# A change to a kernel

A Trainium2 kernel in Tile. Each change is traced through the code before it is run; then its result is given, and at the end why.

## The inputs

From the reference program:

~~~python
D_MODEL = 1024
BATCH = 1
SEQ = 512
DEPTH = 1
N_META = 16
ATT_HEADS = 4
ATT_HEAD_DIM = 64
ATT_V_DIM = 2 * ATT_HEAD_DIM
REC_HEADS = 4
REC_DK = 128
REC_DV = 128
ATT_WIDTH = ATT_HEADS * ATT_V_DIM
REC_WIDTH = REC_HEADS * REC_DV
MIX_WIDTH = ATT_WIDTH + REC_WIDTH
COL_SIZES = (
    ATT_HEADS * 2 * ATT_HEAD_DIM,
    ATT_HEADS * 2 * ATT_HEAD_DIM,
    ATT_WIDTH,
    REC_HEADS * REC_DK,
    REC_HEADS * REC_DK,
    REC_WIDTH,
    REC_WIDTH,
)
IN_COLS = sum(COL_SIZES)
SPLIT_POINTS = tuple(int(v) for v in np.cumsum(COL_SIZES)[:-1])
Q_BLOCK = 128
REC_CHUNK = 64
ROPE_THETA = 10000.0
PEER_HEADS = 8
PEER_QUERY_DIM = 256
N_KEYS = 128
N_EXPERTS = N_KEYS * N_KEYS
PEER_TOPK = 16
PEER_BLOCK = 128
EPS = 1e-6
DEPTH_2 = 4
N_MIXERS = 3
EXPAND = 2
D_INNER = EXPAND * D_MODEL
POOL_WINDOWS = (2, 4, 8, 16)
N_POOL_GROUPS = len(POOL_WINDOWS)
POOL_GROUP = D_INNER // N_POOL_GROUPS
CONV_WIDTH = 3
N_HEADS = 16
QK_NOPE_DIM = 128
QK_ROPE_DIM = 64
Q_LORA_RANK = 384
def setup_inputs(seed=0):
    out = dict(first_inputs(seed))
    for name, value in second_inputs(seed + 1).items():
        if name != "x":
            out[name + "_2"] = value
    return out
def setup_inputs(seed=0):
    import zlib
    import numpy as np
    out = dict(_drawn_inputs(seed))
    spreads = {}
    factors = {'diff_lambda_k2': 4.173,
     'pool_norm_2': 2.777,
     'pool_scale_2': 3.941,
     'conv_norm_2': 2.79,
     'mla_norm_2': 8.0,
     'mla_q_norm_2': 8.0,
     'mla_kv_norm_2': 8.0,
     'final_norm_2': 2.795}
    for name, (base, spread) in spreads.items():
        noise = np.random.default_rng([zlib.crc32(name.encode()), seed]).standard_normal(out[name].shape)
        drawn = base * np.exp(spread * noise) if base else spread * noise
        out[name] = __import__('jax').numpy.asarray(drawn.astype(out[name].dtype))
    for name, factor in factors.items():
        out[name] = (out[name] * factor).astype(out[name].dtype)
    return out
~~~

## The kernel

This version passes the check below. Parts that the changes do not touch are left out, as marked.

~~~python
import math
from contextlib import ExitStack
import numpy as np
import concourse.bass as bass
import concourse.tile as tile
from concourse import mybir
from concourse._compat import with_exitstack
F32 = mybir.dt.float32
F32R = mybir.dt.float32r
F16 = mybir.dt.float16
U32 = mybir.dt.uint32
U16 = mybir.dt.uint16
I32 = mybir.dt.int32
AF = mybir.ActivationFunctionType
OP = mybir.AluOpType
AX = mybir.AxisListType
PSUM = bass.MemoryType.PSUM
DRAM = bass.MemoryType.DRAM
NM = 16
S = 512
T = NM + S
D = 1024
KT = D // 128
H1 = 4
HD = 64
NH2 = 16
EPS = 1e-6
LAM_INIT = 0.8 - 0.6 * math.exp(-0.3 * 0)
ATT_SCALE2 = (128 + 64) ** -0.5
NEG = -1e30
GSCALE = 2.0 ** 14
MAGIC = 12582912.0
SHIFT = 18.0
FILL = 1.8
SIDE = 3.5
WINDOWS = (2, 4, 8, 16)
# ... lines 37 to 42 left out
CST_COLS = _n
# ... lines 44 to 50 left out
VEC_COLS = _n
SEGS = []
# ... lines 53 to 56 left out
NCAND = _o + 8
@with_exitstack
def tile_model(ctx: ExitStack, tc: tile.TileContext, xT, cst, vec, pos, w_in, w_tok, w_out, w_q, subk,
# ... lines 60 to 63 left out
    cp = ctx.enter_context(tc.tile_pool(name="cp", bufs=1))
    hp = ctx.enter_context(tc.tile_pool(name="hp", bufs=1))
    wp = ctx.enter_context(tc.tile_pool(name="wp", bufs=4))
    xp = ctx.enter_context(tc.tile_pool(name="xp", bufs=KT))
    np_ = ctx.enter_context(tc.tile_pool(name="np", bufs=1))
    pm = ctx.enter_context(tc.tile_pool(name="pm", bufs=8, space=PSUM))
    cs = cp.tile([128, CST_COLS - 2 * T - 8 * 128], F32, name="cs")
    vc = cp.tile([128, VEC_COLS], F32, name="vc")
    c0 = _c["perm"][0]
    def ccol(name):
        o, w = _c[name]
        if o > _c["lev"][0]:
            o -= 8 * 128
        return cs[:, o - c0:o - c0 + w]
    def vcol(name, i=0, n=1):
        o, w = _v[name]
        return vc[:, o + i:o + i + n]
    H = hp.tile([128, KT, T], F32, name="H")
# ... lines 82 to 88 left out
    ident = cp.tile([128, 128], F32, name="ident")
# ... lines 90 to 92 left out
    ones = cp.tile([128, 128], F32, name="ones")
    gpsimd.memset(ones, 1.0)
    mhalf = cp.tile([128, 64], F32, name="mhalf")
    gpsimd.memset(mhalf, -0.5)
    def ptile():
        return pm.tile([128, 512], F32, name="mm")
    def load_w(src, n=1024, pool=None, bufs=None):
        pool = pool or wp
        raw = wp.tile([128, 1024], F32, name="wraw", bufs=3)
        sync.dma_start(raw[:, :n], src)
        hi = pool.tile([128, 1024], F32R, name="whi", bufs=bufs)
        scalar.copy(hi[:, :n], raw[:, :n])
        lo = pool.tile([128, 1024], F32R, name="wlo", bufs=bufs)
        vector.tensor_sub(lo[:, :n], raw[:, :n], hi[:, :n].bitcast(F32))
        return hi, lo
    def mm3(ps, sh, sl, mh, ml, start, stop):
        tensor.matmul(ps, sh, mh, start=start, stop=False)
        tensor.matmul(ps, sh, ml, start=False, stop=False)
        tensor.matmul(ps, sl, mh, start=False, stop=stop)
    def mm_steps(ps, w, off, x, stride=128):
        hi, lo = w
        us = 3 * x[0][0].shape[1] / 2400.0
        for k, (xh, xl) in enumerate(x):
            o = off + k * stride
            mm3(ps, hi[:, o:o + 128], lo[:, o:o + 128], xh, xl, k == 0, k == len(x) - 1)
            yield us
    def mm_tile(*args, **kw):
        for _ in mm_steps(*args, **kw):
            pass
    def rstd(ss, n, scale):
        p = ss.shape[0]
        t = np_.tile([128, 32], F32, name="rs_t", bufs=2)
        vector.tensor_scalar(t[:p, :n], ss, scale, EPS, op0=OP.mult, op1=OP.add)
        r = np_.tile([128, 32], F32, name="rs_r", bufs=3)
        gpsimd.tensor_tensor(r[:p, :n], t[:p, :n], mhalf[:p, :n], op=OP.pow)
        return r
    def bcast_cols(ps, r, c, n=4, off=0):
        for t in range(n):
            tensor.matmul(ps[:, off + t * 128:off + (t + 1) * 128],
                          r[:, c + t:c + t + 1].to_broadcast([128, 128]), ident, start=True, stop=True)
    def sumsq(tiles):
        acc = None
        n = tiles[0].shape[1]
        for t in tiles:
            sq = np_.tile([128, T], F32, name="sq", bufs=2)
# ... lines 138 to 140 left out
            else:
                a2 = np_.tile([128, T], F32, name="acc", bufs=2)
# ... lines 143 to 145 left out
    def norm_r(tiles, width):
        acc = sumsq(tiles)
        ss = ptile()
        for t in range(4):
            tensor.matmul(ss[:, t:t + 1], acc[:, t * 128:(t + 1) * 128], ones[:, 0:1], start=True, stop=True)
        r = rstd(ss[:, 0:4], 4, 1.0 / width)
        pb = ptile()
        bcast_cols(pb, r, 0)
        rb = np_.tile([128, T], F32, name="rb", bufs=2)
        scalar.copy(rb[:, :512], pb)
        return r, rb[:, :512]
    def split(x32, n=512, tagp="x", pool=None, bufs=None):
        pool = pool or xp
        hi = pool.tile([128, T if tagp == "x" else n], F32R, name=tagp + "h", bufs=bufs)
        lo = pool.tile([128, T if tagp == "x" else n], F32R, name=tagp + "l", bufs=bufs)
        scalar.copy(hi[:, :n], x32)
        vector.tensor_sub(lo[:, :n], x32, hi[:, :n].bitcast(F32))
        return hi[:, :n], lo[:, :n]
    def split_scaled(src, wc, n=512):
        hi = xp.tile([128, T], F32R, name="xh")
        lo = xp.tile([128, T], F32R, name="xl")
        scalar.activation(hi[:, :n], src, AF.Copy, scale=wc)
        vector.scalar_tensor_tensor(lo[:, :n], src, wc, hi[:, :n].bitcast(F32), op0=OP.mult, op1=OP.subtract)
        return hi[:, :n], lo[:, :n]
    def out_steps(wsrc, parts):
        for dp in range(4):
            w = load_w(wsrc[dp])
            for e in range(2):
                ps = ptile()
                yield from mm_steps(ps, w, e * 512, parts)
                vector.tensor_tensor(h[2 * dp + e], h[2 * dp + e], ps, op=OP.add)
    def accumulate_out(wsrc, parts):
        for _ in out_steps(wsrc, parts):
            pass
    def finish(tiles):
        for t in range(KT):
            sync.dma_start(out[t], tiles[t])
    def token_mix():
        with tc.tile_pool(name="b1", bufs=1, reuse_waits="tile") as bp:
            def at(name="a"):
                return bp.tile([128, T], F32, name="a", bufs=20)
            cossin = bp.tile([128, 2 * T], F32, name="cossin")
            sync.dma_start(cossin, cst[:, 0:2 * T])
            levf = bp.tile([128, 8 * 128], F32, name="AT", bufs=2)
            sync.dma_start(levf, cst[:, l0:l0 + 8 * 128])
            cos, sin = cossin[:, :T], cossin[:, T:]
            lev = bp.tile([128, 8, 128], U16, name="lev")
            vector.tensor_copy(lev, levf.rearrange("p (a b) -> p a b", a=8))
            def small_exp(x, n):
                e = bp.tile([128, 16], F32, name="se", bufs=2)
                scalar.activation(e[:, :n], x, AF.Sigmoid)
                scalar.activation(e[:, 8:8 + n], x, AF.Sigmoid, scale=-1.0)
                vector.reciprocal(e[:, 8:8 + n], e[:, 8:8 + n])
                vector.tensor_tensor(x, e[:, :n], e[:, 8:8 + n], op=OP.mult)
            sm = bp.tile([128, 40], F32, name="sm")
# ... lines 201 to 228 left out
            rt = bp.tile([128, 16], F32, name="rt")
            gpsimd.memset(rt, 0.0)
            vector.tensor_scalar(rt[:NM, 5:6], ss[:NM, 0:1], 1.0 / D, EPS, op0=OP.mult, op1=OP.add)
            vector.tensor_scalar(rt[:, 6:10], ss[:, 1:5], 1.0 / D, EPS, op0=OP.mult, op1=OP.add)
            gpsimd.tensor_tensor(rt[:NM, 0:1], rt[:NM, 5:6], mhalf[:NM, 0:1], op=OP.pow)
            gpsimd.tensor_tensor(rt[:, 1:5], rt[:, 6:10], mhalf[:, 0:4], op=OP.pow)
            rq8 = bp.tile([128, 4], F32, name="rq8")
            vector.tensor_scalar(rq8, rt[:, 1:5], HD ** -0.5, None, op0=OP.mult)
            rq8n = bp.tile([128, 4], F32, name="rq8n")
            vector.tensor_scalar(rq8n, rt[:, 1:5], -(HD ** -0.5), None, op0=OP.mult)
            rb = bp.tile([128, T], F32, name="rb1")
            pb = ptile()
            tensor.matmul(pb[:, 0:NM], rt[:, 0:1].to_broadcast([128, 128]), ident[:, 0:NM], start=True, stop=True)
            scalar.copy(rb[:, 0:NM], pb[:, 0:NM])
            pb = ptile()
            bcast_cols(pb, rt, 1)
            scalar.copy(rb[:, NM:], pb)
            def proj_real(c, x=xs):
                w = load_w(w_in[c])
                ps = ptile()
                mm_tile(ps, w, 0, [(a[:, NM:], b[:, NM:]) for a, b in xs])
                return ps
            def proj_all(c):
                w = load_w(w_in[c])
                res = []
                for s in range(2):
                    ps = ptile()
                    sl = slice(264 * s, 264 * (s + 1))
                    mm_tile(ps[:, :264], w, 0, [(a[:, sl], b[:, sl]) for a, b in xs])
                    res.append((ps[:, :264], sl))
                return res
            def proj_tok(i):
                v = bp.tile([128, 5, 512], F32, name="vt", bufs=2)
                ws = [load_w(w_tok[i, k2]) for k2 in range(4)]
                for t in range(5):
                    ps = ptile()
                    m = NM if t == 0 else 128
                    sl = slice(0, NM) if t == 0 else slice(NM + (t - 1) * 128, NM + t * 128)
                    for kt in range(KT):
                        hi, lo = ws[kt // 2]
                        wsl = slice((kt % 2) * 512, (kt % 2) * 512 + 512)
                        mm3(ps[:m], xs[kt][0][:, sl], xs[kt][1][:, sl], hi[:, wsl], lo[:, wsl],
                            kt == 0, kt == KT - 1)
                    scalar.activation(v[:m, t], ps[:m], AF.Copy, scale=rt[:m, t:t + 1])
                return v
            def rec_proj(hd):
                kf, f, q = at(), at(), at()
                for ps, sl in proj_all(16 + hd):
                    vector.tensor_tensor(f[:, sl], ps, rb[:, sl], op=OP.mult)
                scalar.activation(f, f, AF.Sigmoid)
                vector.tensor_scalar(f, f, omlb[:, hd:hd + 1], lb[:, hd:hd + 1], op0=OP.mult, op1=OP.add)
                vector.tensor_scalar(kf, f, -1.0, 1.0, op0=OP.mult, op1=OP.add)
                ps = proj_real(12 + hd)
                silu_to(q[:, :512], ps, rb[:, NM:])
                return kf, f, q
            def silu_to(dst, ps, rbs):
                vector.tensor_tensor(dst, ps, rbs, op=OP.mult)
                sg = at()
                scalar.activation(sg[:, :512], dst, AF.Sigmoid)
                gpsimd.tensor_tensor(dst, dst, sg[:, :512], op=OP.mult)
            def pairs_of(t, b):
                return t.rearrange("p (n two b) -> p n two b", two=2, b=b)
            def rec_head(hd, kf, f, q):
                AT = bp.tile([128, 4, 512], F32, name="AT", bufs=2)
                ATm = bp.tile([NM, 512], F32, name="ATm", bufs=2)
                qv = q[:, :512]
                tiles = [slice(NM + j * 128, NM + (j + 1) * 128) for j in range(4)]
                pd = ptile()
                for j in range(4):
# ... lines 298 to 306 left out
                while b < 512:
# ... lines 308 to 337 left out
                    if b < 256:
                        nt = bp.tile([128, T // 2], F32, name="tot", bufs=4)
# ... lines 340 to 344 left out
                pl = ptile()
                tensor.matmul(pl[:NM], kf[:, :NM], qv, start=True, stop=True)
                scalar.copy(ATm, pl[:NM])
                yield
                po = ptile()
                vs = slice(hd * 128, (hd + 1) * 128)
                tensor.matmul(po, vr[:NM, 0, vs], ATm, start=True, stop=False)
                for j in range(4):
                    tensor.matmul(po[:, j * 128:], vr[:, j + 1, vs], AT[:, j, :512 - j * 128], start=False, stop=j == 3)
                yield from head_norm(4 + hd, po, vcol("recn", hd))
            def rope(ps, sl, dst, dsl, mul_r):
                n = sl.stop - sl.start
                raw = at()
                if mul_r:
                    vector.tensor_tensor(raw[:, :n], ps, rb[:, sl], op=OP.mult)
                else:
                    scalar.copy(raw[:, :n], ps)
                pr = ptile()
                tensor.matmul(pr[:, :n], ccol("perm"), raw[:, :n], start=True, stop=True)
                t1 = at()
                vector.tensor_tensor(t1[:, :n], pr[:, :n], sin[:, sl], op=OP.mult)
                gpsimd.tensor_tensor(raw[:, :n], raw[:, :n], cos[:, sl], op=OP.mult)
                vector.tensor_tensor(dst[:, dsl], raw[:, :n], t1[:, :n], op=OP.add)
            def att_k(hd):
                kT = at()
                for ps, sl in proj_all(4 + hd):
                    rope(ps, sl, kT, sl, True)
                return kT
            def att_q(hd):
                qT = at()
                rope(proj_real(hd), slice(NM, T), qT, slice(0, S), False)
                return qT
            def att_head(hd, kT, qT):
                po = ptile()
                for i in range(4):
                    nk = NM + (i + 1) * 128
                    pr = []
                    cf = bp.tile([128, 12], F32, name="cf", bufs=6)
                    for p in range(2):
                        rows = slice(p * 64, (p + 1) * 64)
                        lq = qT[rows, i * 128:(i + 1) * 128]
                        s = at()
                        ps = ptile()
                        n0 = min(nk, 512)
                        tensor.matmul(ps[:, :n0], lq, kT[rows, :n0], start=True, stop=True)
                        scalar.copy(s[:, :nk - 128], ps[:, :nk - 128])
                        m0 = n0 - (nk - 128)
                        vector.tensor_tensor(s[:, nk - 128:n0], ps[:, nk - 128:n0], ccol("causal")[:, :m0], op=OP.add)
                        if nk > 512:
                            ps = ptile()
                            tensor.matmul(ps[:, :nk - 512], lq, kT[rows, 512:nk], start=True, stop=True)
                            vector.tensor_tensor(s[:, 512:nk], ps[:, :nk - 512], ccol("causal")[:, m0:], op=OP.add)
                        vector.reduce_max(cf[:, p:p + 1], s[:, :nk], axis=AX.X)
                        vector.tensor_scalar(cf[:, p:p + 1], cf[:, p:p + 1], rq8n[:, i:i + 1], -SHIFT,
                                             op0=OP.mult, op1=OP.add)
                        scalar.activation(s[:, :nk], s[:, :nk], AF.Sigmoid, bias=cf[:, p:p + 1],
                                          scale=rq8[:, i:i + 1], accum_out=cf[:, 4 + p:5 + p])
                        pr.append(s)
                        yield
                    vector.reciprocal(cf[:, 6:8], cf[:, 4:6])
                    vector.tensor_tensor(cf[:, 8:9], cf[:, 7:8], neglam, op=OP.mult)
                    vector.tensor_scalar(pr[1][:, :nk], pr[1][:, :nk], cf[:, 8:9], None, op0=OP.mult)
                    w = pr[0]
                    vector.scalar_tensor_tensor(w[:, :nk], pr[0][:, :nk], cf[:, 6:7], pr[1][:, :nk],
                                                op0=OP.mult, op1=OP.add)
                    yield
                    pt = ptile()
                    for j in range(i + 1):
                        tensor.transpose(pt[:, j * 128:(j + 1) * 128], w[:, NM + j * 128:NM + (j + 1) * 128], ident)
                    pt2 = ptile()
                    tensor.transpose(pt2[:NM, :128], w[:, :NM], ident)
                    wT = at()
                    scalar.copy(wT[:, :nk - NM], pt[:, :nk - NM])
                    wm = bp.tile([NM, 128], F32, name="wm", bufs=2)
                    scalar.copy(wm, pt2[:NM, :128])
                    yield
                    vs = slice(hd * 128, (hd + 1) * 128)
                    qs = slice(i * 128, (i + 1) * 128)
                    tensor.matmul(po[:, qs], va[:NM, 0, vs], wm, start=True, stop=False)
                    for j in range(i + 1):
                        tensor.matmul(po[:, qs], va[:, j + 1, vs], wT[:, j * 128:(j + 1) * 128], start=False,
                                      stop=j == i)
                yield from head_norm(hd, po, subw)
            heads = [None] * 8
            rgs = [None] * 4
            def head_norm(i, po, wc):
# ... lines 431 to 442 left out
                vector.scalar_tensor_tensor(o[:, :512], o[:, :512], wc, pb, op0=OP.mult, op1=OP.mult)
                heads[i] = o
                yield
            def gate_proj(hd):
                sg = at()
                silu_to(sg[:, :512], proj_real(24 + hd), rb[:, NM:])
                rgs[hd] = sg
            live = []
            def advance(n=1):
                for _ in range(n):
                    for g in list(live):
                        if next(g, live) is live:
                            live.remove(g)
            vr = proj_tok(1)
            cur = rec_proj(0)
            live.append(rec_head(0, *cur))
            cur = rec_proj(1)
            live.append(rec_head(1, *cur))
            advance(2)
            va = proj_tok(0)
            advance(6)
            cur = rec_proj(2)
            advance(6)
            live.append(rec_head(2, *cur))
            cur = rec_proj(3)
            live.append(rec_head(3, *cur))
            for hd in range(4):
                kT = att_k(hd)
                advance(2)
                qT = att_q(hd)
                advance(2)
                live.append(att_head(hd, kT, qT))
                advance(3)
                gate_proj(hd)
                advance(3)
            while live:
                advance()
            mixed = []
            for i, o in enumerate(heads):
                if i >= 4:
                    vector.tensor_tensor(o[:, :512], o[:, :512], rgs[i - 4][:, :512], op=OP.mult)
                mixed.append(split(o[:, :512]))
            for dt in range(KT):
                w = load_w(w_out[dt])
                ps = ptile()
                mm_tile(ps, w, 0, mixed)
                vector.tensor_tensor(h[dt], h[dt], ps, op=OP.add)
    def peer():
        with tc.tile_pool(name="ped", bufs=1, space=DRAM, reuse_waits="tile") as dp:
            hid_d = dp.tile([32, 128, 4, 512], F32, name="hid_d")
            g_d = dp.tile([32, 128, 16, 4, 32], F32, name="g_d")
            with tc.tile_pool(name="pe", bufs=1, reuse_waits="tile") as bp:
                peer_u(bp, hid_d, g_d)
                peer_v(bp, hid_d, g_d)
    def peer_u(bp, hid_d, g_d):
        sk = bp.tile([128, 16, 128], F32, name="b8", bufs=2)
        sync.dma_start(sk, subk)
        xw = [split_scaled(h[kt], vcol("ffn", kt)) for kt in range(KT)]
        r, rb = norm_r(h, D)
        iota50 = bp.tile([128, NCAND], F32, name="iota50")
        gpsimd.iota(iota50, pattern=[[1, NCAND]], base=0, channel_multiplier=0,
                    allow_small_or_imprecise_dtypes=True)
        iota16 = bp.tile([128, 128], F16, name="iota16")
        gpsimd.iota(iota16, pattern=[[1, 128]], base=0, channel_multiplier=0,
                    allow_small_or_imprecise_dtypes=True)
        sv = [bp.tile([128, 8, 2, 16], F32, name="sv%d" % t) for t in range(4)]
        si = [bp.tile([128, 8, 2, 16], U32, name="si%d" % t) for t in range(4)]
        def list_scores(c, q):
# ... lines 511 to 514 left out
            for t in range(4):
# ... lines 516 to 518 left out
                rep = bp.tile([128, 128], F32, name="rep", bufs=2)
# ... lines 520 to 525 left out
        for c in range(16):
# ... lines 527 to 531 left out
            last = bp.tile([128, 512], F32, name="qT", bufs=3)
# ... lines 533 to 535 left out
        for kt in range(KT):
            t = np_.tile([128, T], F32, name="sq", bufs=2)
            vector.scalar_tensor_tensor(t[:, :512], h[kt], vcol("ffn", kt), rb, op0=OP.mult, op1=OP.mult)
            xn.append(split(t[:, :512]))
        iT = bp.tile([128, 512], F32, name="iT")
        jT = bp.tile([128, 512], F32, name="jT")
        gT = bp.tile([128, 512], F32, name="gT")
        gL = bp.tile([128, 512], F32, name="gL")
        def topk(tt):
            ts_ = slice(tt * 128, (tt + 1) * 128)
            svt = sv[tt]
            sf = bp.tile([128, 8, 2, 16], F32, name="sf", bufs=1)
            vector.tensor_copy(sf, si[tt])
            cand = bp.tile([128, 8, NCAND], F32, name="cand", bufs=1)
            ecand = bp.tile([128, 8, NCAND], F32, name="ecand", bufs=1)
# ... lines 551 to 561 left out
            tv = bp.tile([128, 8, 16], F32, name="tv", bufs=2)
            tp = bp.tile([128, 8, 16], U32, name="tp", bufs=2)
            for hd in range(8):
                rep = bp.tile([128, 128], F32, name="rep", bufs=2)
# ... lines 566 to 571 left out
            tpf = bp.tile([128, 8, 16], F32, name="tpf", bufs=1)
            vector.tensor_copy(tpf, tp)
            ex = bp.tile([128, 8, 16], F32, name="ex", bufs=2)
            for hd in range(0, 8, 2):
                oh = bp.tile([128, 2, 16, NCAND], F32, name="b8", bufs=2)
# ... lines 577 to 583 left out
            exi = bp.tile([128, 2, 128], I32, name="exi", bufs=1)
            ij = bp.tile([128, 3, 128], F32, name="ij", bufs=2)
# ... lines 586 to 593 left out
            z = bp.tile([128, 16], F32, name="z", bufs=2)
# ... lines 595 to 604 left out
            g16 = bp.tile([128, 128], F16, name="g16", bufs=1)
# ... lines 606 to 608 left out
        def gates(nb):
            stg = bp.tile([128, 128, 32], F32, name="stg", bufs=2)
            for q4 in range(8):
                ohs = []
                for q in range(4):
                    n = nb * 32 + q4 * 4 + q
                    oj = bp.tile([128, 128], F16, name="oj", bufs=8)
                    oi = bp.tile([128, 2, 128], F16, name="oi", bufs=8)
# ... lines 617 to 630 left out
        def u_tile(e):
            w = load_w(u_t[e])
            ps = ptile()
            mm_tile(ps, w, 0, xn)
            hid = bp.tile([128, 512], F32, name="hid", bufs=4)
            scalar.activation(hid, ps, AF.Gelu)
            scalar.dma_start(hid_d[e // 4, :, e % 4], hid)
        def select():
            for tt in range(4):
                yield from topk(tt)
                for nb in range(4):
                    yield from gates(tt * 4 + nb)
        side = select()
        us = 0.0
# ... lines 645 to 649 left out
        for _ in side:
            pass
    def peer_v(bp, hid_d, g_d):
        acc = [ptile() for _ in range(KT)]
        for gr in range(32):
            gg = bp.tile([128, 16, 4, 32], F32, name="stg", bufs=2)
            sync.dma_start(gg, g_d[gr])
            hh = bp.tile([128, 4, 512], F32, name="b8", bufs=2)
            sync.dma_start(hh, hid_d[gr])
            for q in range(4):
                e = gr * 4 + q
                w = load_w(v_t[e])
                m = np_.tile([128, T], F32, name="sq", bufs=2)
# ... lines 663 to 670 left out
    def norm_in_place(name):
        r, rb = norm_r(h, D)
        for kt in range(KT):
            vector.scalar_tensor_tensor(h[kt], h[kt], vcol(name, kt), rb, op0=OP.mult, op1=OP.mult)
    def pool_layer(L):
        with tc.tile_pool(name="pl", bufs=1, reuse_waits="tile") as bp:
            xw = [split_scaled(h[kt], vcol("pool%d" % L, kt)) for kt in range(KT)]
            r, rb = norm_r(h, D)
            def u_part(g):
                res = []
                w = WINDOWS[g]
                for c in range(4):
# ... lines 683 to 685 left out
                    u = bp.tile([128, T], F32, name="u", bufs=4)
# ... lines 687 to 689 left out
                    while k < w:
                        s2 = bp.tile([128, T], F32, name="s", bufs=3)
# ... lines 692 to 694 left out
                    p = bp.tile([128, 512], F32, name="p", bufs=2)
                    vector.scalar_tensor_tensor(p, s[:, NM:], 1.0 / w, u[:, NM:], op0=OP.mult, op1=OP.subtract)
                    f = bp.tile([128, 16], F32, name="f", bufs=2)
# ... lines 698 to 701 left out
            def z_part(g):
                res = []
                for c in range(4):
                    wt = load_w(pw_in[L, 16 + g * 4 + c])
                    ps = ptile()
                    mm_tile(ps, wt, 0, xw)
                    z = bp.tile([128, 512], F32, name="zz", bufs=5)
                    vector.tensor_tensor(z, ps, rb, op=OP.mult)
                    scalar.activation(z, z, AF.Silu)
                    res.append(z)
                return res
            def grp_part(g, pooled, z):
                res = []
                for c2 in range(2):
                    wt = load_w(pw_grp[L, g, c2])
                    for e in range(2):
                        c = 2 * c2 + e
                        ps = ptile()
                        mm_tile(ps, wt, e * 512, pooled)
                        vector.scalar_tensor_tensor(z[c], ps, vcol("ps%d" % L, g * 4 + c), z[c], op0=OP.mult, op1=OP.mult)
                        res.append(split(z[c], tagp="mx", pool=bp, bufs=6))
                return res
# ... lines 724 to 730 left out
    def conv_layer():
        with tc.tile_pool(name="cl", bufs=1, reuse_waits="tile") as bp:
            xw = [split_scaled(h[kt], vcol("conv", kt)) for kt in range(KT)]
            r, rb = norm_r(h, D)
            rb2 = bp.tile([128, 512], F32, name="rb2")
            vector.tensor_tensor(rb2, rb, rb, op=OP.mult)
            def proj(c):
                wt = load_w(cw_in[c])
                ps = ptile()
                mm_tile(ps, wt, 0, xw)
                return ps
            mixed = []
            for c in range(16):
                pc = proj(16 + c)
                t1 = bp.tile([128, 512], F32, name="t1", bufs=3)
                scalar.copy(t1, pc)
                ph = proj(32 + c)
                ch = bp.tile([128, T], F32, name="ch", bufs=2)
# ... lines 749 to 751 left out
                y = bp.tile([128, 512], F32, name="y", bufs=3)
# ... lines 753 to 756 left out
                z = bp.tile([128, 512], F32, name="zz", bufs=3)
# ... lines 758 to 767 left out
    def mla_layer():
        with tc.tile_pool(name="ml", bufs=1, reuse_waits="tile") as bp:
            def tt():
                return bp.tile([128, 512], F32, name="t", bufs=18)
            xw = [split_scaled(h[kt], vcol("mla", kt)) for kt in range(KT)]
            r, rb = norm_r(h, D)
            posi = bp.tile([128, 512], I32, name="t", bufs=18)
# ... lines 775 to 788 left out
            cos = bp.tile([128, 512], F32, name="cos")
            sin = bp.tile([128, 512], F32, name="sin")
            scalar.activation(sin, ang, AF.Sin)
            sgn = bp.tile([128, 2], F32, name="sgn")
# ... lines 793 to 798 left out
            def rope(src, dst):
                pr = ptile()
                tensor.matmul(pr, ccol("perm"), src, start=True, stop=True)
                t1 = np_.tile([128, T], F32, name="sq", bufs=2)[:, :512]
                vector.tensor_tensor(t1, pr, sin, op=OP.mult)
                vector.tensor_tensor(src, src, cos, op=OP.mult)
                vector.tensor_tensor(dst, src, t1, op=OP.add)
# ... lines 806 to 813 left out
            krt = bp.tile([128, 512], F32, name="krt")
            rope(lat[5], krt)
            for c in range(5):
                hi = bp.tile([128, 512], F32R, name="lth", bufs=5)
                lo = bp.tile([128, 512], F32R, name="ltl", bufs=5)
# ... lines 819 to 824 left out
            rqs = bp.tile([128, 8], F32, name="rqs")
            rqn = bp.tile([128, 4], F32, name="rqn")
# ... lines 827 to 829 left out
            rkvb = bp.tile([128, 512], F32, name="rkvb")
# ... lines 831 to 834 left out
            def query(e):
                w = load_w(mw_q[e], 384)
                ps = ptile()
                yield from mm_steps(ps, w, 0, ql)
                t = tt()
                scalar.copy(t, ps)
                qn[e] = t
            def query_rope(e2):
                w = load_w(mw_q[NH2 + e2], 384)
                ps = ptile()
                yield from mm_steps(ps, w, 0, ql)
                t0 = tt()
                scalar.copy(t0, ps)
                yield 0.0
                t = tt()
                rope(t0, t)
                qr[e2] = t
            def keys(e):
                w = load_w(mw_k[e], 256)
                ps = ptile()
                yield from mm_steps(ps, w, 0, kvl)
                t = tt()
                vector.tensor_tensor(t, ps, rkvb, op=OP.mult)
                kn[e] = t
            def values(e2):
                hi, lo = load_w(mw_v[e2], 512)
                v = bp.tile([128, 4, 256], F32, name="vv", bufs=3)
                for t in range(4):
                    ps = ptile()
                    tsl = slice(t * 128, (t + 1) * 128)
                    for k in range(2):
                        ks = slice(k * 256, (k + 1) * 256)
                        mm3(ps[:, :256], kvl[k][0][:, tsl], kvl[k][1][:, tsl], hi[:, ks], lo[:, ks], k == 0, k == 1)
                    scalar.activation(v[:, t], ps[:, :256], AF.Copy, scale=rqs[:, 4 + t:5 + t])
                    yield 0.66
                vv[e2] = v
            def gate(e):
                wt = load_w(mw_in[6 + e])
                ps = ptile()
                yield from mm_steps(ps, wt, 0, xw)
                z = tt()
                vector.tensor_tensor(z, ps, rb, op=OP.mult)
                sg = np_.tile([128, T], F32, name="sq", bufs=2)
                scalar.activation(sg[:, :512], z, AF.Sigmoid)
                gpsimd.tensor_tensor(z, z, sg[:, :512], op=OP.mult)
                zz[e] = z
            def project(g):
                parts = [mixed.pop(4 * g + q) for q in range(4)]
                yield from out_steps(mw_out[g], parts)
            st = {}
            def unit_a(e, i):
# ... lines 886 to 892 left out
                cf = bp.tile([128, 4], F32, name="cf", bufs=8)
# ... lines 894 to 901 left out
            def unit_b(e, i):
                s = st[e, i]
                nk = (i + 1) * 128
                pt = ptile()
                for j in range(i + 1):
                    tensor.transpose(pt[:, j * 128:(j + 1) * 128], s[:, j * 128:(j + 1) * 128], ident)
                sT = tt()
                scalar.copy(sT[:, :nk], pt[:, :nk])
                st[e, i] = sT
            po = {}
            def unit_c(e, i):
                sT = st.pop((e, i))
                if i == 0:
                    po[e] = ptile()
                qs = slice(i * 128, (i + 1) * 128)
                v = vv[e // 2]
                for j in range(i + 1):
                    tensor.matmul(po[e][:, qs], v[:, j, e % 2 * 128:(e % 2 + 1) * 128], sT[:, j * 128:(j + 1) * 128],
                                  start=j == 0, stop=j == i)
            def base():
                yield from values(0)
                yield from query_rope(0)
                yield from query(0)
                yield from keys(0)
                yield from query(1)
                yield from keys(1)
                yield from gate(0)
                for e in range(16):
                    while at_head[0] < e:
                        yield None
                    if e + 2 < 16:
                        if e % 2 == 0:
                            yield from values(e // 2 + 1)
                            yield from query_rope(e // 2 + 1)
                        yield from query(e + 2)
                        yield from keys(e + 2)
                    if e + 1 < 16:
                        yield from gate(e + 1)
            feed = [base()]
            turn = [0]
            def pull(us):
                while us > 0 and feed:
                    blocked = 0
                    for _ in range(len(feed)):
                        turn[0] += 1
                        g = feed[turn[0] % len(feed)]
                        c = next(g, feed)
                        if c is feed:
                            feed.remove(g)
                            break
                        if c is None:
                            blocked += 1
                            continue
                        us -= c
                        break
                    if blocked and blocked >= len(feed):
                        return
            def need(*tests):
                while not all(k in d for d, k in tests):
                    pull(0.5)
            units = [(e, i) for e in range(16) for i in range(4)]
            for u in range(-2, 64):
                if u + 2 < 64:
                    e, i = units[u + 2]
                    need((qn, e), (kn, e), (qr, e // 2), (vv, e // 2))
                    unit_a(e, i)
                    pull(FILL)
                if 0 <= u + 1 < 64:
                    unit_b(*units[u + 1])
# ... lines 971 to 988 left out
        if stop is None or name in stop:
            f()
    finish(h)
_ARGS = ["xT", "cst", "vec", "pos", "w_in", "w_tok", "w_out", "w_q", "subk", "u_t", "v_t", "pw_in", "pw_grp",
# ... lines 993 to 996 left out
    def put(name, a):
        o, w = _c[name]
        c[:, o:o + w] = a
# ... lines 1000 to 1019 left out
def _tiles(w, k, n=128):
    K, N = w.shape
    return np.ascontiguousarray(w.reshape(K // 128, 128, N // n, n).transpose(2, 1, 0, 3)).reshape(N // n, 128, -1)
def _pack(inp):
# ... lines 1024 to 1029 left out
    def put(name, v, i=0):
        v = v.reshape(-1, 128).T
        o = _v[name][0] + i
        vec[:, o:o + v.shape[1]] = v
# ... lines 1034 to 1047 left out
    put("subln", g["diff_subln_w"])
    for i, n in enumerate(("q1", "k1", "q2", "k2")):
        o = _v["lam"][0] + i
        vec[:HD, o] = g["diff_lambda_" + n][0]
    a["vec"] = vec
    a["pos"] = g["positions_2"].reshape(1, S)
    w = g["w_in"][0]
    a["w_in"] = _tiles(w, 8)
    tok = np.stack([w[:, 1024:1536], w[:, 2560:3072]])
    a["w_tok"] = tok.reshape(2, 4, 2, 128, 512).transpose(0, 1, 3, 2, 4).reshape(2, 4, 128, 1024)
    a["w_out"] = _tiles(g["w_out"][0], 8)
    a["w_q"] = _tiles(g["peer_w_query"][0], 8)
    a["subk"] = g["peer_subkeys"][0].reshape(16, 128, 128).transpose(2, 0, 1)
    a["u_t"] = g["peer_u"][0].reshape(128, 128, 8, 128).transpose(0, 3, 2, 1).reshape(128, 128, 1024)
    a["v_t"] = g["peer_v"][0].reshape(128, 128, 1024)
    a["pw_in"] = np.stack([_tiles(g["pool_w_in_2"][l], 8) for l in range(2)])
    def pairs(w):
        t = _tiles(w, 4)
        return t.reshape(-1, 2, 128, 512).transpose(0, 2, 1, 3).reshape(-1, 128, 1024)
    def quarters(w):
        return np.stack([pairs(w[i * 512:(i + 1) * 512]) for i in range(4)])
    a["pw_grp"] = np.stack([np.stack([pairs(g["pool_w_grp_2"][l, i]) for i in range(4)]) for l in range(2)])
    a["pw_out"] = np.stack([quarters(g["pool_w_out_2"][l]) for l in range(2)])
    a["cw_in"] = _tiles(g["conv_w_in_2"][0], 8)
    a["cw_out"] = quarters(g["conv_w_out_2"][0])
    w = g["mla_w_in_2"][0]
    a["mw_in"] = _tiles(np.concatenate([w[:, :640], w[:, 640:704], w[:, 640:704], w[:, 704:]], 1), 8)
    w = g["mla_w_q_up_2"][0].reshape(384, 16, 192)
    nope = _tiles(w[:, :, :128].reshape(384, -1), 3)
    rope = _tiles(np.ascontiguousarray(w[:, :, 128:]).reshape(384, -1), 3)
    a["mw_q"] = np.concatenate([nope, rope], 0)
    w = g["mla_w_kv_up_2"][0].reshape(256, 16, 256)
    a["mw_k"] = _tiles(np.ascontiguousarray(w[:, :, :128]).reshape(256, -1), 2)
    v = np.ascontiguousarray(w[:, :, 128:]).reshape(2, 128, 8, 256)
    a["mw_v"] = v.transpose(2, 1, 0, 3).reshape(8, 128, 512)
    a["mw_out"] = quarters(g["mla_w_out_2"][0])
    return {k: np.ascontiguousarray(a[k]) for k in _ARGS}
def kernel(**inputs):
# ... lines 1086 to 1091 left out
    for name in _ARGS:
        arrays[f"in_{name}_dram"] = packed[name]
        args.append(nc.dram_tensor(f"in_{name}_dram", packed[name].shape, mybir.dt.from_np(packed[name].dtype),
                                   kind="ExternalInput").ap())
    args.append(nc.dram_tensor("out_0_dram", (KT, 128, S), F32, kind="ExternalOutput").ap())
# ... lines 1097 to 1102 left out
~~~

## The check

Each version is built for the chip and then run in the instruction-level simulator with its race detector on. The run must end, and the outputs must be finite and agree with the reference within bounds. A version can fail by a data race, a semaphore race, a deadlock, NaN or inf, wrong values, a read of memory that it has not written, or a refusal by the build. The simulator fills memory that was never written with NaN and refuses most reads of bytes that still belong to an earlier tile. Tile gives a tile its slot at its first write; tiles of one tag take their slots in the order in which the code first writes them, while other ready work may be reordered; a deadlock over slots is found when the kernel is built.

## Change 1, to the kernel above

~~~diff
--- before.py
+++ after.py
@@ -32,7 +32,8 @@
 MAGIC = 12582912.0
 SHIFT = 18.0
 FILL = 1.8
-SIDE = 3.5
+FILL1 = 1.2
+SIDE = 3.7
 WINDOWS = (2, 4, 8, 16)
 _c = {}
 _n = 0
@@ -177,6 +178,26 @@
     def accumulate_out(wsrc, parts):
         for _ in out_steps(wsrc, parts):
             pass
+    def puller(feed):
+        turn = [0]
+        def pull(us):
+            while us > 0 and feed:
+                blocked = 0
+                for _ in range(len(feed)):
+                    turn[0] += 1
+                    g = feed[turn[0] % len(feed)]
+                    c = next(g, feed)
+                    if c is feed:
+                        feed.remove(g)
+                        break
+                    if c is None:
+                        blocked += 1
+                        continue
+                    us -= c
+                    break
+                if blocked and blocked >= len(feed):
+                    return
+        return pull
     def finish(tiles):
         for t in range(KT):
             sync.dma_start(out[t], tiles[t])
@@ -243,10 +264,10 @@
             pb = ptile()
             bcast_cols(pb, rt, 1)
             scalar.copy(rb[:, NM:], pb)
-            def proj_real(c, x=xs):
+            def proj_real(c):
                 w = load_w(w_in[c])
                 ps = ptile()
-                mm_tile(ps, w, 0, [(a[:, NM:], b[:, NM:]) for a, b in xs])
+                yield from mm_steps(ps, w, 0, [(a[:, NM:], b[:, NM:]) for a, b in xs])
                 return ps
             def proj_all(c):
                 w = load_w(w_in[c])
@@ -254,11 +275,10 @@
                 for s in range(2):
                     ps = ptile()
                     sl = slice(264 * s, 264 * (s + 1))
-                    mm_tile(ps[:, :264], w, 0, [(a[:, sl], b[:, sl]) for a, b in xs])
+                    yield from mm_steps(ps[:, :264], w, 0, [(a[:, sl], b[:, sl]) for a, b in xs])
                     res.append((ps[:, :264], sl))
                 return res
-            def proj_tok(i):
-                v = bp.tile([128, 5, 512], F32, name="vt", bufs=2)
+            def proj_tok(i, v):
                 ws = [load_w(w_tok[i, k2]) for k2 in range(4)]
                 for t in range(5):
                     ps = ptile()
@@ -269,18 +289,19 @@
                         wsl = slice((kt % 2) * 512, (kt % 2) * 512 + 512)
                         mm3(ps[:m], xs[kt][0][:, sl], xs[kt][1][:, sl], hi[:, wsl], lo[:, wsl],
                             kt == 0, kt == KT - 1)
+                        yield 0.64
                     scalar.activation(v[:m, t], ps[:m], AF.Copy, scale=rt[:m, t:t + 1])
-                return v
+                have.add(i)
             def rec_proj(hd):
                 kf, f, q = at(), at(), at()
-                for ps, sl in proj_all(16 + hd):
+                for ps, sl in (yield from proj_all(16 + hd)):
                     vector.tensor_tensor(f[:, sl], ps, rb[:, sl], op=OP.mult)
                 scalar.activation(f, f, AF.Sigmoid)
                 vector.tensor_scalar(f, f, omlb[:, hd:hd + 1], lb[:, hd:hd + 1], op0=OP.mult, op1=OP.add)
                 vector.tensor_scalar(kf, f, -1.0, 1.0, op0=OP.mult, op1=OP.add)
-                ps = proj_real(12 + hd)
+                ps = yield from proj_real(12 + hd)
                 silu_to(q[:, :512], ps, rb[:, NM:])
-                return kf, f, q
+                ready.append(rec_head(hd, kf, f, q))
             def silu_to(dst, ps, rbs):
                 vector.tensor_tensor(dst, ps, rbs, op=OP.mult)
                 sg = at()
@@ -346,6 +367,8 @@
                 tensor.matmul(pl[:NM], kf[:, :NM], qv, start=True, stop=True)
                 scalar.copy(ATm, pl[:NM])
                 yield
+                while 1 not in have:
+                    yield
                 po = ptile()
                 vs = slice(hd * 128, (hd + 1) * 128)
                 tensor.matmul(po, vr[:NM, 0, vs], ATm, start=True, stop=False)
@@ -365,16 +388,16 @@
                 vector.tensor_tensor(t1[:, :n], pr[:, :n], sin[:, sl], op=OP.mult)
                 gpsimd.tensor_tensor(raw[:, :n], raw[:, :n], cos[:, sl], op=OP.mult)
                 vector.tensor_tensor(dst[:, dsl], raw[:, :n], t1[:, :n], op=OP.add)
-            def att_k(hd):
-                kT = at()
-                for ps, sl in proj_all(4 + hd):
+            def att_proj(hd):
+                kT, qT = at(), at()
+                for ps, sl in (yield from proj_all(4 + hd)):
                     rope(ps, sl, kT, sl, True)
-                return kT
-            def att_q(hd):
-                qT = at()
-                rope(proj_real(hd), slice(NM, T), qT, slice(0, S), False)
-                return qT
+                ps = yield from proj_real(hd)
+                rope(ps, slice(NM, T), qT, slice(0, S), False)
+                ready.append(att_head(hd, kT, qT))
             def att_head(hd, kT, qT):
+                while 0 not in have:
+                    yield
                 po = ptile()
                 for i in range(4):
                     nk = NM + (i + 1) * 128
@@ -445,48 +468,50 @@
                 yield
             def gate_proj(hd):
                 sg = at()
-                silu_to(sg[:, :512], proj_real(24 + hd), rb[:, NM:])
+                ps = yield from proj_real(24 + hd)
+                silu_to(sg[:, :512], ps, rb[:, NM:])
                 rgs[hd] = sg
-            live = []
-            def advance(n=1):
-                for _ in range(n):
-                    for g in list(live):
-                        if next(g, live) is live:
-                            live.remove(g)
-            vr = proj_tok(1)
-            cur = rec_proj(0)
-            live.append(rec_head(0, *cur))
-            cur = rec_proj(1)
-            live.append(rec_head(1, *cur))
-            advance(2)
-            va = proj_tok(0)
-            advance(6)
-            cur = rec_proj(2)
-            advance(6)
-            live.append(rec_head(2, *cur))
-            cur = rec_proj(3)
-            live.append(rec_head(3, *cur))
-            for hd in range(4):
-                kT = att_k(hd)
-                advance(2)
-                qT = att_q(hd)
-                advance(2)
-                live.append(att_head(hd, kT, qT))
-                advance(3)
-                gate_proj(hd)
-                advance(3)
-            while live:
-                advance()
-            mixed = []
-            for i, o in enumerate(heads):
-                if i >= 4:
-                    vector.tensor_tensor(o[:, :512], o[:, :512], rgs[i - 4][:, :512], op=OP.mult)
-                mixed.append(split(o[:, :512]))
-            for dt in range(KT):
-                w = load_w(w_out[dt])
-                ps = ptile()
-                mm_tile(ps, w, 0, mixed)
-                vector.tensor_tensor(h[dt], h[dt], ps, op=OP.add)
+            vr = bp.tile([128, 5, 512], F32, name="vt", bufs=2)
+            va = bp.tile([128, 5, 512], F32, name="vt", bufs=2)
+            live, ready, have = [], [], set()
+            def base():
+                def throttle():
+                    while len(ready) > 1:
+                        yield None
+                yield from rec_proj(0)
+                yield from rec_proj(1)
+                yield from proj_tok(1, vr)
+                yield from att_proj(0)
+                yield from proj_tok(0, va)
+                for hd in (2, 3):
+                    yield from throttle()
+                    yield from rec_proj(hd)
+                    yield from throttle()
+                    yield from att_proj(hd - 1)
+                yield from throttle()
+                yield from att_proj(3)
+                for hd in range(4):
+                    yield from gate_proj(hd)
+                while None in heads[4:]:
+                    yield None
+                parts = []
+                for hd in range(4):
+                    o = heads[4 + hd]
+                    vector.tensor_tensor(o[:, :512], o[:, :512], rgs[hd][:, :512], op=OP.mult)
+                    parts.append(split(o[:, :512]))
+                yield from out_steps(w_out[1], parts)
+            feed = [base()]
+            pull = puller(feed)
+            while feed or live or ready:
+                while ready and len(live) < 3:
+                    live.append(ready.pop(0))
+                if not live:
+                    pull(1.0)
+                for g in list(live):
+                    if next(g, live) is live:
+                        live.remove(g)
+                    pull(FILL1)
+            accumulate_out(w_out[0], [split(o[:, :512]) for o in heads[:4]])
     def peer():
         with tc.tile_pool(name="ped", bufs=1, space=DRAM, reuse_waits="tile") as dp:
             hid_d = dp.tile([32, 128, 4, 512], F32, name="hid_d")
@@ -938,24 +963,7 @@
                     if e + 1 < 16:
                         yield from gate(e + 1)
             feed = [base()]
-            turn = [0]
-            def pull(us):
-                while us > 0 and feed:
-                    blocked = 0
-                    for _ in range(len(feed)):
-                        turn[0] += 1
-                        g = feed[turn[0] % len(feed)]
-                        c = next(g, feed)
-                        if c is feed:
-                            feed.remove(g)
-                            break
-                        if c is None:
-                            blocked += 1
-                            continue
-                        us -= c
-                        break
-                    if blocked and blocked >= len(feed):
-                        return
+            pull = puller(feed)
             def need(*tests):
                 while not all(k in d for d, k in tests):
                     pull(0.5)
@@ -1055,7 +1063,6 @@
     a["w_in"] = _tiles(w, 8)
     tok = np.stack([w[:, 1024:1536], w[:, 2560:3072]])
     a["w_tok"] = tok.reshape(2, 4, 2, 128, 512).transpose(0, 1, 3, 2, 4).reshape(2, 4, 128, 1024)
-    a["w_out"] = _tiles(g["w_out"][0], 8)
     a["w_q"] = _tiles(g["peer_w_query"][0], 8)
     a["subk"] = g["peer_subkeys"][0].reshape(16, 128, 128).transpose(2, 0, 1)
     a["u_t"] = g["peer_u"][0].reshape(128, 128, 8, 128).transpose(0, 3, 2, 1).reshape(128, 128, 1024)
@@ -1066,6 +1073,8 @@
         return t.reshape(-1, 2, 128, 512).transpose(0, 2, 1, 3).reshape(-1, 128, 1024)
     def quarters(w):
         return np.stack([pairs(w[i * 512:(i + 1) * 512]) for i in range(4)])
+    w = g["w_out"][0]
+    a["w_out"] = np.stack([pairs(w[:512]), pairs(w[512:])])
     a["pw_grp"] = np.stack([np.stack([pairs(g["pool_w_grp_2"][l, i]) for i in range(4)]) for l in range(2)])
     a["pw_out"] = np.stack([quarters(g["pool_w_out_2"][l]) for l in range(2)])
     a["cw_in"] = _tiles(g["conv_w_in_2"][0], 8)
~~~

### Trace

1. Hunks in order.
- Constants: `FILL1 = 1.2` added, `SIDE` 3.5 to 3.7.
- `puller` is the old `pull` of `mla_layer` lifted out; Python state only.
- `proj_real`, `proj_all`, `proj_tok`, `rec_proj`, `gate_proj` become generators. Tags: `mm` (8 PSUM banks), `wraw` (3), `whi`/`wlo` (4 each), `a` (20), `vt` (2).
- `rec_head` and `att_head` spin on `have` before `po = ptile()`.
- `att_k` and `att_q` merge into `att_proj`.
- New driver: `base()`, at most 3 live heads; `split` into `xh`/`xl` (pool `xp`, 8 slots each); `out_steps(w_out[1], parts)`, then `accumulate_out(w_out[0], ...)`.
- `_pack`: `w_out` becomes two stacks of `pairs`.

2. Does the new `w_out` layout match `out_steps`? `w[:512]` is [512, 1024]. `_tiles` gives [8, 128, 512], holding 4 k-tiles of 128 columns. `pairs` gives [4, 128, 1024], with output tile 2dp+e at offset e*512. `mm_steps(ps, w, e * 512, parts)` reads offsets e*512 + k*128 for k = 0..3; the last is 896:1024. Rows 0:512 meet `heads[:4]` and rows 512:1024 meet `heads[4:]`, the order of the old `mixed`. Each `ps` is a fresh bank with `start` on k = 0, and both halves are added into `h[2 * dp + e]`. The layout holds.

3. Are `vr` and `va` written before they are read? `have.add(i)` follows the last `scalar.activation(v[:m, t], ...)`. `rec_head` spins until 1 is in `have`, `att_head` until 0 is. `proj_tok(1, vr)` and `proj_tok(0, va)` keep the old indices. Two tiles, two `vt` slots. The reads `vr[:NM, 0, vs]` and `va[:NM, 0, vs]` stay inside the `m = NM` rows written at t = 0. `rgs[hd]` is set by the four `gate_proj` calls before the `parts` loop, which `while None in heads[4:]` also guards.

4. Does the Python driver end? `throttle` yields None while `ready` holds more than one head; `pull` returns on `blocked >= len(feed)`, and live heads go on stepping. `base` reaches both `proj_tok` calls before its first `throttle`, so heads spinning on `have` are released. It ends.

5. `whi`/`wlo`: `proj_tok` holds four pairs in four slots across its yields. Only `base` calls `load_w` until the feed is empty, and the next `load_w` is written after all 40 `mm3` calls, so its slot comes from matmuls earlier on TensorE. No cycle from this tag alone.

6. `xh`/`xl`: `xs` is built in lines left out. Its last readers are the matmuls of `gate_proj(3)`, written before the four `split` calls of `parts`. With four more for `heads[:4]`, at most 8 new pairs live in 8 slots.

7. PSUM count while an attention head, a recurrent head and `base` interleave. Each `att_head` holds `po` throughout. `pt`, `pt2` and the score `ps` are written and read within one step. `proj_all` holds two banks until the caller reads them; `rope` adds `pr`. Three `po`, two projection banks and two transient banks give 7 of 8. The lifetime of `pd` lies in lines left out. The printed lines fit.

8. The tag `a` has 20 slots, and a slot frees only after the last access to its tile. What each holder keeps:
- `rec_proj`: `kf, f, q` (3), plus a short `sg`.
- `att_proj`: `kT, qT` (2), plus `raw` and `t1` inside `rope` (2, short).
- live `att_head`: `kT, qT`, two `s` tiles, and `wT` at the transpose step. After the step with `scalar_tensor_tensor(w[:, :nk], ...)` the second `s` is dead, so the peak is 4 per head, not 5.
- finished head: `o` in `heads[i]`, kept until its `split`.
- `gate_proj`: `rgs[hd]` kept until the `parts` loop, plus one `sg` in `silu_to`.
Whether `o` comes from `at()` is in lines left out.

9. Pace of the feed. One `proj_real` step costs 3*512/2400 = 0.64, so `pull(1.2)` takes two steps; a `proj_all` step costs 0.33, so four. `rec_proj` and `att_proj` cost 16*0.33 + 8*0.64 = 10.4 each, about 8 pulls. `proj_tok` costs 40 steps, 20 pulls. `gate_proj` costs 4 pulls. An `att_head` needs 4 steps per i, 16 in all, plus `head_norm`.
- rec0 and rec1 go live after about 8 pulls each, and run while `proj_tok(1, vr)` proceeds.
- att0 goes live after `att_proj(0)` and spins about 20 pulls on `have`, holding only `kT, qT`.
- With one or two heads live, a new head arrives every 4 to 8 rounds, while att0 needs 17 or more. So rec2 and att1 fill `live` to 3.
- With three live, a round gives three pulls, so a projection takes about 3 rounds. rec3 and att2 queue in `ready`, and `throttle` then blocks.

10. Count at that middle point: att0 4, att1 4, rec2 3 plus its working tiles, rec3 queued 3, att2 queued 2, `rope` temporaries 2, finished outputs of rec0 and rec1 up to 2. The total is 20 before the working tiles of rec2. Correction: the `rope` temporaries die before att2 is queued, yet `kT` and `qT` are live during the second `rope`, so 4 stands during that step. By then att0 may be near its end and still holding 4.

11. Count near the end. No `throttle` precedes the gates. When `att_proj(3)` is queued, the four `gate_proj` calls take 16 pulls, about 6 rounds. Live: for instance att1 or att2, rec3, and att2 or att3, so 4 + 4 + 3. Queued att3: 2. `rgs`: 4, plus 1 `sg`. Finished outputs of rec0, rec1, rec2, att0: up to 4. The total is 22 if the outputs use `a`, 18 if not, again before the working tiles of rec3. In the written order the last accesses of the `rgs` tiles come after rec3 ends, since `while None in heads[4:]` holds back the `parts` loop.

12. Does an overflow become a cycle? Tiles of one tag are first written in code order. A twenty-first `s` waits for a release. The releasing accesses, such as the `po` matmuls reading `wT` or later reads of `kT`, are written later and mostly depend on newer `a` tiles, which queue behind the waiting one. Some relief remains, because a slot is taken only at the first write and other ready work may move ahead. In the passing order the gates were spread out.

13. Weighing. Layout, guards and operands close in steps 2 to 6, and Tile orders the data accesses, so races and wrong values are unlikely. The first fault to be met would be at build: a slot cycle on tag `a`, at the point of step 10 or step 11, with `mm` second. The printed holders alone reach 18 to 20 of 20 slots, and the remainder sits in lines left out, so this is probable rather than certain. The forecast is a deadlock over slots found at build.

Verdict before the run: it deadlocks (chance of passing: 42 in 100).

### Result

The version passed the check.

## Why change 1 passed

A near version read memory that it had not written, or went out of bounds:

~~~text
RuntimeError: Attempt to read data for sbuf tensor vt_217 (id: 53) accessed memory that's uninitialized
~~~

From that version to this one:

~~~diff
--- before.py
+++ after.py
@@ -292,4 +292,5 @@
                         yield 0.64
                     scalar.activation(v[:m, t], ps[:m], AF.Copy, scale=rt[:m, t:t + 1])
+                have.add(i)
             def rec_proj(hd):
                 kf, f, q = at(), at(), at()
@@ -367,4 +368,6 @@
                 scalar.copy(ATm, pl[:NM])
                 yield
+                while 1 not in have:
+                    yield
                 po = ptile()
                 vs = slice(hd * 128, (hd + 1) * 128)
@@ -394,4 +397,6 @@
                 ready.append(att_head(hd, kT, qT))
             def att_head(hd, kT, qT):
+                while 0 not in have:
+                    yield
                 po = ptile()
                 for i in range(4):
@@ -469,5 +474,5 @@
             vr = bp.tile([128, 5, 512], F32, name="vt", bufs=2)
             va = bp.tile([128, 5, 512], F32, name="vt", bufs=2)
-            live, ready = [], []
+            live, ready, have = [], [], set()
             def base():
                 def throttle():
~~~

The easiest place to break was the pair of `vt` tiles. The change creates `vr` and `va` before `base()` runs and fills them inside the generator `proj_tok`, while heads already run in `live`. `base()` yields from `rec_proj(0)` and `rec_proj(1)` before `proj_tok(1, vr)`, and from `att_proj(0)` before `proj_tok(0, va)`. The deciding rule comes from the code: a read must be written into the program after the writes that fill its tile, because a read issued earlier has no write to follow. `have.add(i)` comes after the last `scalar.activation(v[:m, t], ps[:m], AF.Copy, ...)`. `while 1 not in have` and `while 0 not in have` hold each head before `po = ptile()`.

The near version lacks these lines and stops with "Attempt to read data for sbuf tensor vt_217 (id: 53) accessed memory that's uninitialized". The message does not say which `vt` tile. The printed lines do not settle it either. `rec_head` reads all five blocks of `vr` in one step, after a number of steps set in lines left out, while `proj_tok(1, vr)` takes 40 steps. `att_head(0)` reads blocks 0 and 1 of `va` on its fifth step, and how far `proj_tok(0, va)` has come by then depends on how many heads are live, since each live head gives one pull a round. The passing kernel needed no guard, since each `proj_tok` ran whole before any head that reads its tile was advanced. Behaviour on a chip: not run.

The trace in hindsight. Step 3 found the guards on `have`, but steps 10 to 13 ranked a slot cycle above them. Step 11 says "The total is 22 if the outputs use `a`, 18 if not". Step 13 says "The printed holders alone reach 18 to 20 of 20 slots". Those sums put every head at its peak at once, and the 22 of step 11 and the 20 of step 10 count finished outputs whose tag is not printed.

The printed holders stay within the 20 slots. `len(live) < 3` allows three heads at 4 tiles, or 12. At the gates, a queued `att_head` adds 2 and four `sg` tiles plus one in `silu_to` add 5, so 19 of 20. `throttle` lets `att_proj(3)` start with one head queued, so two can be queued at the gates: two attention heads and one recurrent head live give 11, the two queued give 4 and the gates give 5, or 20 of 20. No printed count passes 20, so the printed lines showed no overflow; the tag of `o` lies in lines left out.

The false step is the forecast of step 13, a slot cycle on tag `a` at build; the version built and passed.

To carry over. When a projection becomes a generator interleaved with its consumers, check that each consumer's read of the filled tile is written into the program only after the last write. Forecast a slot deadlock only where the printed holders of a tag exceed its `bufs`.
